# A change to a kernel

A Trainium2 kernel in raw Bass. Each change is traced through the code before it is run; then its result is given, and at the end why.

## The inputs

From the reference program:

~~~python
D_MODEL = 1024
BATCH = 1
SEQ = 256
DEPTH = 2
CHUNK = 64
Q_BLOCK = 128
MLA_HEADS = 8
MLA_NOPE = 64
MLA_ROPE = 32
MLA_V = 64
MLA_Q_RANK = 256
MLA_KV_RANK = 128
ROPE_THETA = 10000.0
CONV_GROUPS = 4
CONV_GROUP_WIDTH = 64
CONV_CH = CONV_GROUPS * CONV_GROUP_WIDTH
CONV_WIDTH = 3
SB_HEADS = 4
SB_HEAD_DIM = 64
SB_WIDTH = SB_HEADS * SB_HEAD_DIM
D_MIX = MLA_HEADS * MLA_V + CONV_CH + SB_WIDTH
IN_SIZES = (MLA_Q_RANK, MLA_KV_RANK, MLA_ROPE,
            CONV_CH, CONV_CH, CONV_CH,
            SB_WIDTH, SB_WIDTH, SB_WIDTH)
IN_COLS = sum(IN_SIZES)
IN_SPLITS = tuple(int(v) for v in np.cumsum(IN_SIZES)[:-1])
PEER_HEADS = 8
PEER_N_KEYS = 128
PEER_N_EXPERTS = PEER_N_KEYS * PEER_N_KEYS
PEER_D_KEY = 256
PEER_HALF = PEER_D_KEY // 2
PEER_TOPK = 16
PEER_TOKEN_BLOCK = 128
LN_EPS = 1e-5
RMS_EPS = 1e-6
DEEPNORM_ALPHA = (2.0 * DEPTH) ** 0.25
DEEPNORM_BETA = (8.0 * DEPTH) ** -0.25
NEG_INF = -1e30
GRID_W = 64
CTX_LEN = 256
HEAD_DIM = 64
N_Q_HEADS = 8
def setup_inputs(seed=0):
    out = dict(first_inputs(seed))
    for name, value in second_inputs(seed + 1).items():
        if name != "x":
            out[name + "_2"] = value
    return out
def setup_inputs(seed=0):
    import zlib
    import numpy as np
    out = dict(_drawn_inputs(seed))
    spreads = {}
    factors = {'q_norm_g': 8.0,
     'kv_norm_g': 8.0,
     'norm_pre_mix_2': 2.801,
     'norm_post_mix_2': 2.749,
     'norm_post_ffn_2': 2.94,
     'sink_2': 64.0}
    for name, (base, spread) in spreads.items():
        noise = np.random.default_rng([zlib.crc32(name.encode()), seed]).standard_normal(out[name].shape)
        drawn = base * np.exp(spread * noise) if base else spread * noise
        out[name] = __import__('jax').numpy.asarray(drawn.astype(out[name].dtype))
    for name, factor in factors.items():
        out[name] = (out[name] * factor).astype(out[name].dtype)
    return out
~~~

## The kernel

This version passes the check below. Parts that the changes do not touch are left out, as marked.

~~~python
import itertools
import math
from contextlib import ExitStack
import numpy as np
import concourse.bass as bass
from concourse import mybir
P = 128
D = 1024
DC = D // P
S = 256
NT = S // P
LAYERS = 2
# ... lines 13 to 32 left out
CONST = {}
# ... lines 34 to 76 left out
def network(nc, d, out):
# ... lines 78 to 80 left out
    with ctx:
        ctx.enter_context(nc.allow_non_contiguous_dma(reason="small vectors and column blocks of weights"))
        def sb(name, shape, dt=f32):
            return ctx.enter_context(nc.sbuf_tensor(name, shape, dt))
        def sem(name):
            return ctx.enter_context(nc.semaphore(name))
        NW, WC = 3, 2048
        WIDE = 36
        NS = 9
        NR = NS - 3
        K_ = sb("consts", [P, NCONST])
        X = sb("X", [P, NT, D])
        XC = sb("XC", [P, NT, D])
        XN = sb("XN", [P, NT, D])
        HT = sb("HT", [P, DC, S])
        HN = sb("HN", [P, D])
        W = sb("W", [P, NW, WC])
        RING = sb("RING", [P, NR, D])
        ACC = sb("ACC", [P, D])
# ... lines 100 to 106 stand in the diff
        MC = sb("MC", [P, 4, MODC])
        KC0 = sb("KC0", [P, 4, S])
        VC0 = sb("VC0", [P, NT, P])
# ... lines 110 to 115 left out
        MV = sb("MV", [P, NT, 2])
# ... lines 117 to 119 left out
        RSD = sb("RSD", [P, NT, 2])
# ... lines 121 to 128 left out
        ACTS = sb("ACTS", [P, PICKS])
        POS = sb("POS", [P, NT], i32)
        WK = sb("WORK", [P, 16384])
        def const(name):
            lo, hi = CONST[name]
            return K_[:, lo:hi]
        ident = const("ident")
# ... lines 136 to 158 left out
        LTT = carve(12800, 3 * S).rearrange("p (c s) -> p c s", c=3)
# ... lines 160 to 188 left out
        LTTB = carve(7716, 3 * P).rearrange("p (c s) -> p c s", c=3)
        QT1B = carve(6916, 1024).rearrange("p (h s) -> p h s", h=H1)
        PQB = carve(5124, 2048).rearrange("p (u s) -> p u s", u=SETS)
        DIAG = carve(5124, 3072).rearrange("p (k n) -> p k n", k=24)
# ... lines 193 to 196 left out
        SLOT = [RING[:, s, :] for s in range(NR)] + [carve(16384 - (NS - s) * D, D) for s in range(NR, NS)]
# ... lines 198 to 206 left out
        for who, nb in (("l", 4), ("c", 2)):
            at = 8704
# ... lines 209 to 221 left out
        filled = sem("filled")
        emptied = {"V": sem("emptied_by_vector"), "A": sem("emptied_by_scalar")}
        w_landed = [sem(f"w_landed{i}") for i in range(2 * NW)]
        w_passed = sem("w_passed")
        v_step, a_step = sem("v_step"), sem("a_step")
# ... lines 227 to 233 stand in the diff
        marks = {}
# ... lines 235 to 250 left out
        def landed(n):
            if n < WIDE:
                return w_landed[place(n)], 16 * (n // (2 * NW) + 1)
# ... lines 254 to 259 stand in the diff
            return marks[kind, p]
        banks, order = {}, []
        by_count = {"V": 0, "A": 0}
        def wait_full(eng, name):
            n = banks[name][0]
            eng.wait_ge(filled, n + 1)
            return BK[n % RB]
        def wait_empty(eng, *names):
            for name in names:
                _, by, count = banks[name]
                eng.wait_ge(emptied[by], count)
# ... lines 271 to 275 left out
        GATES = {("b0", 0): (0, 1), ("b1", 0): (3, 1), ("c0", 1): (0, 2), ("c0", 2): (3, 4), ("l1", 1): (3, 4)}
# ... lines 277 to 287 left out
        def _(pe):
            passed = [0]
            chunks = []
            def open_bank(name, by):
                n = len(order)
                if n >= RB:
                    wait_empty(pe, order[n - RB])
                by_count[by] += 1
                banks[name] = (n, by, by_count[by])
                order.append(name)
                return BK[n % RB]
            def weight(src):
                n = len(chunks)
                k, cols = src.shape[1], src.shape[2]
                at = place(n)
# ... lines 303 to 309 left out
            def last_read(mm, closing):
                if closing:
                    mm.then_inc(filled, 1)
                    chunks[-1]["free"] = (filled, closing)
                else:
                    passed[0] += 1
                    mm.then_inc(w_passed, 1)
# ... lines 317 to 327 stand in the diff
                    mm = pe.transpose(b[0:rows, j * P:(j + 1) * P], a, ident)
                mm.then_inc(filled, 1)
            def cols_of(w_, c0, n, k=DC):
# ... lines 331 to 349 left out
            def ada(p, aw, whos, groups, beside=None):
                nw = len(whos)
                src = aw.rearrange("(k p) n -> p k n", p=P)
                groups = list(groups)
                for kind, q in columns_order(groups):
                    half = groups.index(q) % 2
                    if kind == "mr":
                        at = group_column(q)
# ... lines 358 to 367 left out
                    if q < 8:
                        b = open_bank(("mc", p, q), "A")
                        for j in range(4):
                            mm = pe.matmul(b[:, j * nw:(j + 1) * nw], ROWT[:, half, j * P:(j + 1) * P],
                                           const("who")[:, whos[0]:whos[-1] + 1], start=True, stop=True)
                        mm.then_inc(filled, 1)
                        continue
# ... lines 375 to 381 stand in the diff
                    transposes(("hT", p, i, c2), by[c2 % 2],
# ... lines 383 to 385 left out
            def block1(l):
# ... lines 387 to 390 left out
                def wch(c0, n):
                    return weight(win[:, :, c0:c0 + n])
                w = wch(0, 256)
# ... lines 394 to 400 stand in the diff
                pe.wait_ge(mark("lat", p), 1)
                transposes(("lt", p, 0), "V", [LNQ[:, t, j * P:(j + 1) * P] for j in range(2) for t in range(NT)])
                transposes(("lt", p, 1), "V", [LNQ[:, t, QR:QR + P] for t in range(NT)])
                wait_empty(pe, ("sq", p), ("sk", p))
                for i, (kt, qt) in enumerate(((0, 0), (1, 1), (0, 1))):
# ... lines 406 to 409 left out
                    mm.then_inc(filled, 1)
                w = weight(d["w_uq"][l].rearrange("(k p) n -> p k n", p=P))
                wait_empty(pe, ("lt", p, 0), ("lt", p, 1))
                for t in range(NT):
                    for j, (c0, n) in enumerate(((0, 5 * QK), (5 * QK, 3 * QK))):
# ... lines 415 to 420 left out
                        else:
                            mm.then_inc(filled, 1)
# ... lines 423 to 477 left out
                for t in range(NT):
                    b = open_bank(("mo", p, t), "V")
                    for h in range(H1):
                        for kt in range(t + 1):
                            at = t * 1024 + (h * (t + 1) + kt) * P
                            mm = pe.matmul(b[:, h * VD:(h + 1) * VD], PT1[:, at:at + P], V1[:, kt, h, :],
                                           start=(kt == 0), stop=(kt == t))
                    mm.then_inc(filled, 1)
# ... lines 486 to 491 left out
                for j in range(4):
                    w = weight(wo[:, :, j * 256:(j + 1) * 256])
# ... lines 494 to 500 stand in the diff
                for i in range(4):
# ... lines 502 to 509 left out
                def scores(t, i):
# ... lines 511 to 515 left out
                    mm.then_inc(filled, 1)
# ... lines 517 to 522 left out
            def by_halves(name, by, src, t, tokens, columns):
                b = open_bank(name, by)
                T = slice(t * P, (t + 1) * P)
# ... lines 526 to 539 left out
            def tile1(l, t):
                p, q = f"b{l}", (f"b{l}", t)
                aw = d["ada_w"][l]
                T = slice(t * P, (t + 1) * P)
# ... lines 544 to 549 left out
                win = d["w_in"][l].rearrange("(k p) n -> p k n", p=P)
                by_halves(("in", q, 0), "A", win[:, :, 0:416], t, [(0, 416)], [])
# ... lines 552 to 558 stand in the diff
                for i, (kt, qt) in enumerate(((0, 0),) if t == 0 else ((1, 1), (0, 1))):
                    b = open_bank(("z", q, i), "A")
# ... lines 561 to 563 left out
                    mm.then_inc(filled, 1)
                w = weight(d["w_uq"][l].rearrange("(k p) n -> p k n", p=P))
                wait_empty(pe, ("lt", q))
                for j, (c0, n) in enumerate(((0, 5 * QK), (5 * QK, 3 * QK))):
# ... lines 568 to 572 left out
                    else:
                        mm.then_inc(filled, 1)
# ... lines 575 to 609 left out
                mm.then_inc(filled, 1)
# ... lines 611 to 616 left out
                for h in range(H1):
                    for kt in range(t + 1):
                        at = (h * (t + 1) + kt) * P
                        mm = pe.matmul(b[:, h * VD:(h + 1) * VD], PT1B[:, at:at + P], V1B[:, kt, h, :],
                                       start=(kt == 0), stop=(kt == t))
                mm.then_inc(filled, 1)
# ... lines 623 to 625 left out
                transposes(("cT", q, 1), "A", [XN[:, t, c * P:(c + 1) * P] for c in (4, 5)])
                wait_empty(pe, ("cT", q, 0), ("cT", q, 1))
# ... lines 628 to 634 stand in the diff
                lifted(1)
# ... lines 636 to 641 left out
                def scores(i):
# ... lines 643 to 647 left out
                    mm.then_inc(filled, 1)
# ... lines 649 to 658 left out
                for i, k in enumerate(picks):
                    g = gather(ls, ts, 1, k)
                    pe.wait_ge(rows_in[g % NS], 16 * (g // NS + 1))
                    for hf in range(2):
                        mm = pe.matmul(bs[hf][:, :], DIAG[:, i, :], SLOT[g % NS][:, hf * 512:(hf + 1) * 512],
                                       start=(i == 0), stop=(i == len(picks) - 1))
                        if hf == 0 and i == len(picks) - 1:
                            mm.then_inc(filled, 1)
                    mm.then_inc(slots_passed, 1)
                pe.matmul(bs[1][0:1, 0:1], ident[0:1, 0:1], ident[0:1, 1:2], start=False, stop=True, skip_group_check=True).then_inc(filled, 1)
            def block2(p, l, who, kv_only=False):
                S2, PT2, WB = S2_[who], PT2_[who], WB_[who]
# ... lines 671 to 677 stand in the diff
                at = {"q0": 0, "q1": 256, "kv": 512, "u0": 768, "u1": 1024}
                for i, name in enumerate(todo):
                    w = weight(win[:, :, at[name]:at[name] + 256])
# ... lines 681 to 684 left out
                if not kv_only:
# ... lines 686 to 690 left out
                    for c in range(4):
# ... lines 692 to 695 left out
                        mm.then_inc(filled, 1)
# ... lines 697 to 786 left out
                for j in range(4):
                    w = weight(wo[:, :, j * 256:(j + 1) * 256])
                    if j == 0:
                        wait_empty(pe, ("fo", p, 0), ("fo", p, 1), *[("cT", p, i) for i in range(2) if who == "c"])
# ... lines 791 to 799 stand in the diff
                    bs = []
                    for g, src in enumerate((wg, wu)):
                        w = weight(src[:, :, c * 256:(c + 1) * 256])
                        if c == 0 and g == 0:
                            wait_hT(p, 2)
                        for j in range(2):
# ... lines 806 to 811 left out
                            if g == 1 and j == 0:
                                mm.then_inc(filled, 1)
# ... lines 814 to 817 left out
                for c in range(NF // 2):
                    w = weight(wd[c])
                    for t in range(NT):
                        for hf in range(2):
# ... lines 822 to 825 left out
                            if c == NF // 2 - 1 and (t, hf) != (1, 1):
                                mm.then_inc(filled, 1)
# ... lines 828 to 831 left out
            pe.wait_ge(mark("cact", "all"), 1)
# ... lines 833 to 856 stand in the diff
                    pass
        @block.sync
        def _(sp):
            early = CONST["who"][1]
            sp.dma_start(K_[:, 0:early], d["consts"][:, 0:early]).then_inc(ident_in, 16)
# ... lines 862 to 865 left out
            for e in stream:
                if e is chunks[2 * NW]:
                    sp.dma_start(X[:, :, :], d["x"][0].rearrange("(t p) n -> p t n", p=P)).then_inc(x_loaded, 16)
                if e is chunks[12]:
                    sp.dma_start(K_[:, early:NCONST], d["consts"][:, early:NCONST]).then_inc(consts_in, 16)
                if e is chunks[8 * NW]:
                    sp.dma_start(XC[:, :, :], d["ctx_2"][0].rearrange("(t p) n -> p t n", p=P)).then_inc(ctx_loaded, 16)
                if "dst" in e:
                    n = e["n"]
                    if held_before(n) >= 0:
                        sp.wait_ge(*chunks[held_before(n)]["free"])
                    sp.dma_start(e["dst"], e["src"]).then_inc(landed(n)[0], 16)
                else:
                    if e["after"]:
                        sp.wait_ge(*e["after"])
                    for dst, src in e["pairs"]:
                        sp.dma_start(dst, src).then_inc(e["landed"], 16)
            sp.wait_ge(mark("xu", "l1"), 2 * NT)
            sp.dma_start(out[0].rearrange("(t p) n -> p t n", p=P), X[:, :, :]).then_inc(stored, 16)
            sp.wait_ge(stored, 16)
        @block.gpsimd
        def _(gp):
            gp.wait_ge(mark("cleared", "all"), 1)
            for s, (a, pq, pk, cw) in enumerate((("ada_b", "q_norm_g", "kv_norm_g", "conv_w"),) * 2):
                gp.dma_start(CIN[0:48, s, :], d[a][s].rearrange("(r c) -> r c", c=P)).then_inc(vectors, 16)
                gp.dma_start(CIN[48:50, s, :], d[pq][s].rearrange("(r c) -> r c", c=P)).then_inc(vectors, 16)
                gp.dma_start(CIN[50:51, s, :], d[pk][s].rearrange("(r c) -> r c", c=P)).then_inc(vectors, 16)
                gp.dma_start(CIN[51:57, s, :], d[cw][s].rearrange("w (r c) -> (w r) c", c=P)).then_inc(vectors, 16)
            for s in range(2):
                gp.dma_start(CIN[0:48, 2 + s, :], d["b_ada_2"][s].rearrange("(r c) -> r c", c=P)).then_inc(vectors, 16)
                gp.dma_start(CIN[48:56, 2 + s, :], d["norm_pre_mix_2"][s].rearrange("(r c) -> r c", c=P)).then_inc(vectors, 16)
# ... lines 897 to 902 stand in the diff
            for l in range(LAYERS):
                for t in range(NT):
                    for table in range(2):
                        rows = d[("peer_u", "peer_v")[table]].rearrange("l e n -> (l e) n")
                        for k in range(PICKS):
                            g = gather(l, t, table, k)
                            if table == 0 and k % GP == 0:
                                gp.wait_ge(mark("routed", f"b{l}"), t * GROUPS + k // GP + 1)
                            if g >= NS:
                                gp.wait_ge(*given_back(g - NS))
                            if g < NR:
                                gp.wait_ge(*[e for e in stream if "dst" in e][WIDE - NW + g // 2]["free"])
# ... lines 915 to 917 left out
        def stepper(eng, chain):
            n, last = {}, [None]
            def do(ins, s=chain):
                n[s.name] = n.get(s.name, 0) + 1
                ins.then_inc(s, 1)
                last[0] = (s, n[s.name])
            def settle():
                eng.wait_ge(*last[0])
# ... lines 926 to 929 left out
        def _(act):
            do, settle, n = stepper(act, a_step)
            A = act.activation
            def free(name, ins):
                do(ins, emptied["A"])
                assert n[emptied["A"].name] == banks[name][2] and banks[name][1] == "A", name
            def copy(name, out_, src=None, scale=1.0):
                b = wait_full(act, name)
                free(name, A(out_, b[:, :] if src is None else src(b), ACT.Copy, scale=scale))
# ... lines 939 to 951 left out
            def modulate(p, i, chunks=(1, 3)):
                m, sh = MODS[p], (0 if i == 0 else 16)
                for c2 in chunks:
                    b = wait_full(act, ("hT", p, i, c2))
                    for j in range(2):
                        c = 2 * c2 + j
                        ins = A(HT[:, c, :], b[:, j * S:(j + 1) * S], ACT.Identity,
                                bias=MC[:, m, sh + c:sh + c + 1], scale=MC[:, m, sh + 8 + c:sh + 9 + c])
                        free(("hT", p, i, c2), ins) if j else do(ins)
            def ada(p, whos, groups):
                nw, groups = len(whos), list(groups)
                for kind, q in columns_order(groups):
# ... lines 964 to 968 left out
                             lambda b: b[:, 0:4 * nw].rearrange("p (u n) -> p n u", n=nw))
# ... lines 970 to 976 stand in the diff
                    pass
            def block1(l):
# ... lines 979 to 1014 left out
                for t in range(NT):
                    act.wait_ge(mark("smax", p), t + 1)
                    w = (t + 1) * P
                    for h in range(H1):
                        s_ = S1[:, t * 1024 + h * w:t * 1024 + (h + 1) * w]
                        ins = A(s_, s_, ACT.Exp, bias=MX8[:, t, h:h + 1], accum_out=SUM8[:, t, h:h + 1])
# ... lines 1021 to 1048 left out
            def tile1(l, t):
                p, q = f"b{l}", (f"b{l}", t)
                T = slice(t * P, (t + 1) * P)
                m, steps = MODS[p], 4 * t
                def lifted(i):
                    sh = 16 * i
                    for hf in range(2):
                        b = wait_full(act, ("hT", q, i, hf))
                        for j in range(4):
                            c = 4 * hf + j
                            ins = A(HT[:, c, T], b[:, j * P:(j + 1) * P], ACT.Identity,
                                    bias=MC[:, m, sh + c:sh + c + 1], scale=MC[:, m, sh + 8 + c:sh + 9 + c])
# ... lines 1061 to 1078 left out
                for j in range(3):
                    ins = A(LTTB[:, j, :], b[:, j * P:(j + 1) * P], ACT.Copy, scale=COLV[:, l, 48 + j:49 + j])
# ... lines 1081 to 1107 left out
                for h in range(H1):
                    s_ = S1B[:, h * w:(h + 1) * w]
                    ins = A(s_, s_, ACT.Exp, bias=MX8[:, t, h:h + 1], accum_out=SUM8[:, t, h:h + 1])
# ... lines 1111 to 1134 left out
                for i, k in enumerate(BY_PE[ls, ts]):
                    ins = A(DIAG[:, i, :], ident, ACT.Copy, scale=ACTS[:, k:k + 1])
# ... lines 1137 to 1244 left out
            c0 = block2("c0", 0, "c")
# ... lines 1246 to 1250 left out
            all_of(ada("b0", [0], FIRST))
# ... lines 1252 to 1260 stand in the diff
            gelu(0, 0)
            next(c0)
            all_of(ada("b1", [0], SECOND))
# ... lines 1264 to 1276 left out
            act.wait_ge(mark("xu", "c0"), 2)
# ... lines 1278 to 1284 left out
        def _(ve):
            do, settle, n = stepper(ve, v_step)
            def free(name, ins):
                do(ins, emptied["V"])
                assert n[emptied["V"].name] == banks[name][2] and banks[name][1] == "V", name
# ... lines 1290 to 1299 stand in the diff
                    do(ve.bn_aggr(MV[:, t, :], parts[:, t, :, :]))
                settle()
                do(ve.tensor_tensor(VE[:, :, 0], MV[:, :, 0], MV[:, :, 0], ALU.mult))
# ... lines 1303 to 1322 left out
            def normalise(p, i, src, eps, rms, dst, done):
                stats(p, i, src, eps, rms)
                for t in range(NT):
                    if rms:
                        ins = ve.tensor_scalar(dst[:, t, :], src[:, t, :], RSD[:, t, 0:1], None, ALU.mult)
                    else:
                        ins = ve.tensor_scalar(dst[:, t, :], src[:, t, :], MV[:, t, 0:1], RSD[:, t, 0:1],
# ... lines 1330 to 1332 left out
            def modulate(p, i):
                m, sh = MODS[p], (0 if i == 0 else 16)
                for c2 in (0, 2):
                    b = wait_full(ve, ("hT", p, i, c2))
                    for j in range(2):
                        c = 2 * c2 + j
                        ins = ve.tensor_scalar(HT[:, c, :], b[:, j * S:(j + 1) * S], MC[:, m, sh + 8 + c:sh + 9 + c],
# ... lines 1340 to 1459 left out
            def dots(p, l, t, rounds):
# ... lines 1461 to 1469 left out
            def sums(l, t, rounds):
                k0, nr = rounds
                for k in range(PER * k0, PER * (k0 + nr)):
# ... lines 1473 to 1479 left out
                    if k < 2:
                        ins = ve.tensor_scalar(acc, SLOT[g % NS], ACTS[:, k:k + 1], None, ALU.mult)
                    else:
                        ins = ve.scalar_tensor_tensor(out=acc, in0=SLOT[g % NS], scalar=ACTS[:, k:k + 1], in1=acc,
                                                      op0=ALU.mult, op1=ALU.add)
                    ins.then_inc(slots_free, 1)
            def stage(l, t, table, plan):
                p = f"b{l}"
                if table == 0 and (l or t):
                    do(ve.tensor_copy(HB[:, :], HN[:, :]))
                    settle()
                for k in range(ROUNDS):
                    sums(l, t, (k, 1)) if table else dots(p, l, t, (k, 1))
                    for step in plan.get(k, ()):
                        next(step, None)
                ve.wait_ge(slots_free, vector_done(gather(l, t, table + 1, 0)))
                if table == 0:
                    do(ve.tensor_copy(ACTS[:, 0:1], ACTS[:, 0:1]), mark("dots", p))
                    softmax_weights(p, t)
                    ve.wait_ge(mark("gelu", p), t + 1)
                    do(ve.tensor_tensor(ACTS[:, :], ACTS[:, :], GW[:, t, :], ALU.mult), mark("weighed", p))
                    settle()
                    return
                if (l, t) in SHARED:
                    q = ("b1", SHARED.index((l, t)))
                    for hf in range(2):
                        b = wait_full(ve, ("sum", q, hf))
                        c = slice(hf * 512, (hf + 1) * 512)
                        free(("sum", q, hf), ve.tensor_tensor(ACC[:, c], ACC[:, c], b[:, :], ALU.add))
                    settle()
                do(ve.tensor_tensor(HB[:, :], HB[:, :], ACC[:, :], ALU.add))
                settle()
                do(ve.tensor_tensor(HB[:, :], HB[:, :], GA[:, GATES[p, 0][1], :], ALU.mult))
                settle()
                do(ve.scalar_tensor_tensor(out=X[:, t, :], in0=X[:, t, :], scalar=ALPHA, in1=HB[:, :],
                                           op0=ALU.mult, op1=ALU.add))
                settle()
                moments(p, t)
# ... lines 1518 to 1525 left out
            def inverse(p, t, both=False):
                std_seen[p] += 1
                ve.wait_ge(mark("std", p), std_seen[p])
# ... lines 1529 to 1542 stand in the diff
                do(ve.tensor_scalar(XN[:, t, :], X[:, t, :], MV[:, t, 0:1], RSD[:, t, 0:1], ALU.subtract, ALU.mult),
                   mark("y", p))
            def tile1(l, t):
                p, q = f"b{l}", (f"b{l}", t)
# ... lines 1547 to 1553 stand in the diff
                    do(ve.memset(SKZB, 0.0), mark("zeroed", p))
                    finish_mod(p, p, l, 0, False, 0)
# ... lines 1556 to 1642 left out
                free(("mo", q), ve.tensor_tensor(XN[:, t, 0:512].rearrange("p (h n) -> p h n", h=H1),
                                                 b[:, :].rearrange("p (h n) -> p h n", h=H1),
                                                 RS8[:, t, :].unsqueeze(2).to_broadcast([P, H1, VD]), ALU.mult))
# ... lines 1646 to 1654 stand in the diff
                    c = slice(hf * 512, (hf + 1) * 512)
                    free(("mx", q, hf), ve.tensor_tensor(XN[:, t, c], b[:, :], GA[:, gs[0], c], ALU.mult))
                settle()
                do(ve.scalar_tensor_tensor(out=X[:, t, :], in0=X[:, t, :], scalar=ALPHA, in1=XN[:, t, :], op0=ALU.mult, op1=ALU.add))
# ... lines 1659 to 1665 stand in the diff
                yield
# ... lines 1667 to 1670 left out
            def block1(l):
                p = f"b{l}"
                gs = GATES[p, 0]
                if l == 0:
                    ve.wait_ge(x_loaded, 16)
                normalise(p, 1, X, LN_EPS, False, XN, mark("y", p))
# ... lines 1677 to 1691 stand in the diff
                b = wait_full(ve, ("ch", p))
                free(("ch", p), ve.tensor_tensor(UU[:, :, 2:S + 2], two(b[:, :]), CC, ALU.mult))
# ... lines 1694 to 1729 left out
                for j in range(2):
                    ins = ve.tensor_scalar(LTT[:, j, :], b[:, j * S:(j + 1) * S], COLV[:, l, 48 + j:49 + j], None, ALU.mult)
# ... lines 1732 to 1797 left out
                for t in range(NT):
                    b = wait_full(ve, ("mo", p, t))
                    free(("mo", p, t), ve.tensor_tensor(XN[:, t, 0:512].rearrange("p (h n) -> p h n", h=H1),
                                                        b[:, :].rearrange("p (h n) -> p h n", h=H1),
# ... lines 1802 to 1808 stand in the diff
                    b = wait_full(ve, ("mx", p, j))
                    c = slice(j * 256, (j + 1) * 256)
# ... lines 1811 to 1819 left out
                for _ in route(p, l, 0, 0):
                    pass
# ... lines 1822 to 1828 stand in the diff
                stage(l, 0, 0, every)
                for _ in choices:
# ... lines 1831 to 1863 stand in the diff
                do(ve.reciprocal(RSD[:, :, 0], SD[:, :, 0]))
                settle()
            def rows_over_root(p, i):
                inverse_root(p, i)
                for t in range(NT):
                    ins = ve.tensor_scalar(XN[:, t, :], X[:, t, :], RSD[:, t, 0:1], None, ALU.mult)
                    do(ins, mark("y", p)) if t else do(ins)
                settle()
            def block2(p, l, who, kv_only=False):
# ... lines 1873 to 1875 left out
                if who == "c":
                    for half in range(1 if kv_only else 2):
# ... lines 1878 to 1884 stand in the diff
                    do(ve.memset(WB, 0.0), mark("zero", p))
                if p == "c0":
# ... lines 1887 to 2039 left out
                else:
                    wait_empty(ve, *names)
                    residual(4, gs[1])
                yield
# ... lines 2044 to 2050 stand in the diff
                    for _ in s:
                        pass
            c0, c1 = block2("c0", 0, "c"), block2("c1", 1, "c", kv_only=True)
            block1(0)
            stage(0, 0, 1, {k: [c0] for k in (0, 3, 5, 10, 16, 20, 22, 26, 30)})
            for t in range(NT):
                a = tile1(1, t)
                stage(t, 1 - t, 0, {k: [a] for k in (0, 1, 4, 11, 12, 14, 16, 17, 19, 23, 28)})
                stage(t, 1 - t, 1, {**{k: [a] for k in (0, 1)}, **{8 + (23 * i) // 20: [a] for i in range(5 * GROUPS)}})
                finish(a)
# ... lines 2061 to 2085 left out
~~~

## The check

Each version is built for the chip and then run in the instruction-level simulator with its race detector on. The run must end, and the outputs must be finite and agree with the reference within bounds. A version can fail by a data race, a semaphore race, a deadlock, NaN or inf, wrong values, a read of memory that it has not written, or a refusal by the build. The simulator fills memory that was never written with NaN and refuses most reads of bytes that still belong to an earlier tile.

## Change 1, to the kernel above

~~~diff
--- before.py
+++ after.py
@@ -100,7 +100,7 @@
         JUNK = ACC[:, :].bitcast(bf16).rearrange("p (e n) -> p e n", e=2)
         GA = sb("GA", [P, 5, D])
         ROWT = sb("ROWT", [P, 2, 512])
-        ROWS = sb("ROWS", [P, 2, D])
+        ROWM = sb("ROWM", [P, D])
         COLV = sb("COLV", [P, 5, P])
         CACT = sb("CACT", [P, DC, 32])
         CR = sb("CR", [P, 3, MODC])
@@ -227,7 +227,7 @@
         ident_in, consts_in, conditions = sem("ident_in"), sem("consts_in"), sem("conditions")
         x_loaded, ctx_loaded = sem("x_loaded"), sem("ctx_loaded")
         vectors = sem("vectors")
-        rows_landed, rows_read = sem("rows_landed"), sem("rows_read")
+        row_vectors, rows_landed, wide_rows = sem("row_vectors"), sem("rows_landed"), sem("wide_rows")
         slots_free, slots_passed = sem("slots_free"), sem("slots_passed")
         rows_in = [sem(f"gathered{i}") for i in range(NS)]
         stored = sem("stored")
@@ -254,6 +254,9 @@
             return w_landed[place(n)], 16 * (WIDE // (2 * NW) + (n - WIDE) // NW + 1)
         def held_before(n):
             return n - 2 * NW if n < WIDE + NW else n - NW
+        ROW_AT = {"ada_1": 0, "ada_2": 2, "ln1_g": 4, "ln1_b": 6, "ln2_g": 8, "ln2_b": 10, "ada2_1": 12, "ada2_2": 14,
+                  "post_mix": 16, "post_ffn": 18}
+        NROWS = 20
         def mark(kind, p):
             if (kind, p) not in marks:
                 marks[kind, p] = sem(f"{kind}_{p}")
@@ -317,11 +320,14 @@
                     chunks[-1]["free"] = (w_passed, passed[0])
             def load(pairs, landed, after=None):
                 stream.append({"pairs": pairs, "landed": landed, "after": after})
-            nrows = [0]
-            def load_rows(a, b):
-                load([(ROWS[:, 0, :], a.partition_broadcast(P)), (ROWS[:, 1, :], b.partition_broadcast(P))],
-                     rows_landed, (rows_read, nrows[0]) if nrows[0] else None)
-                nrows[0] += 1
+            def spread_into(b, kind, l, hf, start):
+                r = ROW_AT[kind] + l
+                return pe.matmul(b[:, :], ident[0:NROWS, r:r + 1].to_broadcast([NROWS, P]), ROWM[0:NROWS, hf * 512:(hf + 1) * 512],
+                                 start=start, stop=True)
+            def spread(name, kind, l):
+                for hf in range(2):
+                    b = open_bank((*name, hf), "V")
+                    spread_into(b, kind, l, hf, True).then_inc(filled, 1)
             def transposes(name, by, parts, rows=P):
                 b = open_bank(name, by)
                 for j, a in enumerate(parts):
@@ -375,7 +381,9 @@
                     for who in (u for u in whos if (p, u) in GATES):
                         b = open_bank(("ga", p, who, (q - 8) // 2, q % 2), "A")
                         pe.matmul(b[:, :], const("who")[:, who:who + 1].to_broadcast([P, P]), ROWT[:, half, :],
-                                  start=True, stop=True).then_inc(filled, 1)
+                                  start=True, stop=False)
+                        spread_into(b, ("ada_" if p[0] == "b" else "ada2_") + "12"[(q - 8) // 2], int(p[1]), q % 2, False)\
+                            .then_inc(filled, 1)
             def modulated(p, i, ny, by="VA"):
                 pe.wait_ge(mark("y", p), ny)
                 for c2 in range(4):
@@ -394,7 +402,6 @@
                 wait_hT(p, 0)
                 by_tokens(("ql", p), "A", w, 256, HT)
                 by_tokens(("kl", p), "A", wch(256, 160), 160, HT)
-                load_rows(d["ada_b"][l][2 * D:3 * D], d["ada_b"][l][5 * D:6 * D])
                 for name, c0, by in (("cb", 416, "A"), ("cc", 672, "A"), ("ch", 928, "V"), ("sq", 1184, "A"), ("sk", 1440, "A")):
                     by_columns((name, p), by, wch(c0, 256), HT)
                 by_tokens(("sv", p), "A", wch(1696, 256), 256, HT)
@@ -494,7 +501,6 @@
                     if j == 0:
                         wait_empty(pe, *[("cT", p, i) for i in range(3)])
                     by_tokens(("mx", p, j), "V", w, 256, HT)
-                load_rows(d["ln1_g"][l], d["ln1_b"][l])
                 ada(p, aw, [0], SECOND)
                 modulated(p, 2, 2)
                 pe.wait_ge(mark("skn", p), 32)
@@ -552,7 +558,6 @@
                 by_halves(("in", q, 1), "A", win[:, :, 416:928], t, [], [0, 128, 256, 384])
                 by_halves(("in", q, 2), "A", win[:, :, 928:1440], t, [], [0, 128, 256, 384])
                 by_halves(("in", q, 3), "A", win[:, :, 1440:1952], t, [(256, 256)], [0, 128])
-                load_rows(d["ada_b"][l][2 * D:3 * D], d["ada_b"][l][5 * D:6 * D])
                 pe.wait_ge(mark("lat", p), t + 1)
                 transposes(("lt", q), "A", [LNQB[:, j * P:(j + 1) * P] for j in range(3)])
                 wait_empty(pe, ("in", q, 3))
@@ -628,7 +633,8 @@
                 pe.wait_ge(mark("conv", p), t + 1)
                 for hf in range(2):
                     by_halves(("mx", q, hf), "V", wo[:, :, hf * 512:(hf + 1) * 512], t, [(0, 512)], [])
-                load_rows(d["ln1_g"][l], d["ln1_b"][l])
+                spread(("ln1", p, t, 0), "ln1_g", l)
+                spread(("ln1", p, t, 1), "ln1_b", l)
                 load([(SKNB[:, :, 0, :], d["peer_k1"][l].rearrange("h n d -> n h d")),
                       (SKNB[:, :, 1, :], d["peer_k2"][l].rearrange("h n d -> n h d"))],
                      mark("skn", p), (filled, len(order)))
@@ -671,7 +677,6 @@
                 V, VA = ("V", "VA") if who == "l" else ("A", "AA")
                 if p == "l1":
                     ada("l1", d["w_ada_2"][1], [1], GATE2)
-                    load_rows(d["b_ada_2"][1][5 * D:6 * D], d["norm_post_ffn_2"][1])
                 modulated(p, 0, 1, VA)
                 win = d["w_in_2"][l].rearrange("(k p) n -> p k n", p=P)
                 todo = ["kv"] if kv_only else ["q0", "q1", "kv", "u0", "u1"]
@@ -791,9 +796,10 @@
                     by_tokens(("mx", p, j), V, w, 256, HT)
                 if p == "l0":
                     ada("l1", d["w_ada_2"][1], [1], GATE1)
-                    load_rows(d["b_ada_2"][1][2 * D:3 * D], d["norm_post_mix_2"][1])
                 yield
                 modulated(p, 2, 2, VA)
+                if who == "l":
+                    spread(("post", "l1", l), ("post_mix", "post_ffn")[l], 1)
                 wg = d["w_gate_2"][l].rearrange("(k p) n -> p k n", p=P)
                 wu = d["w_up_2"][l].rearrange("(k p) n -> p k n", p=P)
                 for c in range(NF // 2):
@@ -833,24 +839,29 @@
             ada("b0", d["ada_w"][0], [0], FIRST)
             pe.wait_ge(vectors, 16 * 17)
             transposes(("col", 0), "A", [CIN[:, s, :] for s in range(4)])
+            pe.wait_ge(row_vectors, 16 * 10)
             block1(0)
             ada("c0", d["w_ada_2"][0], [1, 2], FIRST + SECOND + GATE1 + GATE2, beside=lambda i: gather(0, 0, 0, 6 * i + 8))
-            load_rows(d["b_ada_2"][0][2 * D:3 * D], d["b_ada_2"][0][5 * D:6 * D])
             ada("b1", d["ada_w"][1], [0], FIRST, beside=lambda i: gather(0, 0, 0, 10 * i + 64))
-            load_rows(d["norm_post_mix_2"][0], d["norm_post_ffn_2"][0])
+            spread(("post", "c0", 0), "post_mix", 0)
+            spread(("post", "c0", 1), "post_ffn", 0)
             c0 = block2("c0", 0, "c")
             next(c0)
             ada("b1", d["ada_w"][1], [0], SECOND)
-            load_rows(d["ln2_g"][0], d["ln2_b"][0])
+            spread(("ln2", "b0", 0, 0), "ln2_g", 0)
+            spread(("ln2", "b0", 0, 1), "ln2_b", 0)
             tile1(1, 0)
-            load_rows(d["ln2_g"][0], d["ln2_b"][0])
+            spread(("ln2", "b0", 1, 0), "ln2_g", 0)
+            spread(("ln2", "b0", 1, 1), "ln2_b", 0)
             tile1(1, 1)
-            load_rows(d["ln2_g"][1], d["ln2_b"][1])
+            spread(("ln2", "b1", 0, 0), "ln2_g", 1)
+            spread(("ln2", "b1", 0, 1), "ln2_b", 1)
             for _ in c0:
                 pass
             for _ in block2("c1", 1, "c", kv_only=True):
                 pass
-            load_rows(d["ln2_g"][1], d["ln2_b"][1])
+            load([(HN[:, :], d["ln2_g"][1].partition_broadcast(P)), (GA[:, 3, :], d["ln2_b"][1].partition_broadcast(P))],
+                 rows_landed, (mark("dots", "b1"), 2))
             ada("l1", d["w_ada_2"][1], [1], SECOND, beside=lambda i: gather(1, 1, 1, PICKS - 6))
             for p, l in (("l0", 0), ("l1", 1)):
                 for _ in block2(p, l, "l"):
@@ -897,6 +908,13 @@
                 gp.dma_start(CIN[56:64, 2 + s, :], d["norm_pre_ffn_2"][s].rearrange("(r c) -> r c", c=P)).then_inc(vectors, 16)
                 gp.dma_start(SINK[:, s, :], d["sink_2"][s].partition_broadcast(P)).then_inc(vectors, 16)
             gp.dma_start(POS[:, :], d["positions"][0].rearrange("(t p) -> p t", p=P)).then_inc(vectors, 16)
+            for name, (src, c0) in {"ada_1": ("ada_b", 2 * D), "ada_2": ("ada_b", 5 * D), "ln1_g": ("ln1_g", 0), "ln1_b": ("ln1_b", 0),
+                                    "ln2_g": ("ln2_g", 0), "ln2_b": ("ln2_b", 0), "ada2_1": ("b_ada_2", 2 * D),
+                                    "ada2_2": ("b_ada_2", 5 * D), "post_mix": ("norm_post_mix_2", 0),
+                                    "post_ffn": ("norm_post_ffn_2", 0)}.items():
+                gp.dma_start(ROWM[ROW_AT[name]:ROW_AT[name] + 2, :], d[src][:, c0:c0 + D]).then_inc(row_vectors, 16)
+            gp.dma_start(HN[:, :], d["ln1_g"][0].partition_broadcast(P)).then_inc(wide_rows, 16)
+            gp.dma_start(ACC[:, :], d["ln1_b"][0].partition_broadcast(P)).then_inc(wide_rows, 16)
             gp.wait_ge(filled, banks["mx", "b0", 3][0] + 1)
             for e, keys in enumerate((d["peer_k1"], d["peer_k2"])):
                 gp.dma_start(SKN[:, :, e, :], keys[0].rearrange("h n d -> n h d")).then_inc(mark("skn", "b0"), 16)
@@ -970,7 +988,12 @@
                     else:
                         for who in (u for u in whos if (p, u) in GATES):
                             at = GATES[p, who][(q - 8) // 2]
-                            copy(("ga", p, who, (q - 8) // 2, q % 2), GA[:, at, (q % 2) * 512:(q % 2 + 1) * 512])
+                            name, dst = ("ga", p, who, (q - 8) // 2, q % 2), GA[:, at, (q % 2) * 512:(q % 2 + 1) * 512]
+                            if p[0] == "b":
+                                b = wait_full(act, name)
+                                free(name, A(dst, b[:, :], ACT.Identity, bias=const("one")))
+                            else:
+                                copy(name, dst)
                     yield
             def all_of(steps):
                 for _ in steps:
@@ -1252,9 +1275,6 @@
             copy(("col", 0), COLV[:, 0:4, :], lambda b: b[:, :].rearrange("p (s c) -> p s c", s=4))
             block1(0)
             early = ada("c0", [1, 2], FIRST + SECOND + GATE1 + GATE2)
-            for _ in range(22):
-                next(early)
-            act.wait_ge(mark("gated", "b0"), 1)
             all_of(early)
             weigh(0, 0)
             all_of(ada("b1", [0], FIRST))
@@ -1290,10 +1310,6 @@
             def copy(name, out_, src=None):
                 b = wait_full(ve, name)
                 free(name, ve.tensor_copy(out_, b[:, :] if src is None else src(b)))
-            nrows = [0]
-            def rows_here():
-                nrows[0] += 1
-                ve.wait_ge(rows_landed, 32 * nrows[0])
             def mean_squares(p, parts):
                 settle()
                 for t in range(NT):
@@ -1529,14 +1545,24 @@
                 c = slice(0, 2 if both else 1)
                 do(ve.reciprocal(RSD[:, t, c], SD[:, t, c]))
                 settle()
-            def scaled_rows(p, t):
+            def scaled_rows(kind, p, t):
                 inverse(p, t)
-                rows_here()
-                do(ve.scalar_tensor_tensor(out=X[:, t, :], in0=X[:, t, :], scalar=MV[:, t, 0:1], in1=ROWS[:, 0, :],
+                for i, scalar in enumerate((MV, RSD)):
+                    for hf in range(2):
+                        c = slice(hf * 512, (hf + 1) * 512)
+                        b = wait_full(ve, (kind, p, t, i, hf))
+                        free((kind, p, t, i, hf), ve.scalar_tensor_tensor(
+                            out=X[:, t, c], in0=X[:, t, c], scalar=scalar[:, t, 0:1], in1=b[:, :],
+                            op0=(ALU.subtract, ALU.mult)[i], op1=(ALU.mult, ALU.add)[i]))
+                    settle()
+            def scaled_last(p, t):
+                inverse(p, t)
+                ve.wait_ge(rows_landed, 32)
+                do(ve.scalar_tensor_tensor(out=X[:, t, :], in0=X[:, t, :], scalar=MV[:, t, 0:1], in1=HN[:, :],
                                            op0=ALU.subtract, op1=ALU.mult))
                 settle()
-                do(ve.scalar_tensor_tensor(out=X[:, t, :], in0=X[:, t, :], scalar=RSD[:, t, 0:1], in1=ROWS[:, 1, :],
-                                           op0=ALU.mult, op1=ALU.add), rows_read)
+                do(ve.scalar_tensor_tensor(out=X[:, t, :], in0=X[:, t, :], scalar=RSD[:, t, 0:1], in1=GA[:, 3, :],
+                                           op0=ALU.mult, op1=ALU.add), mark("last_rows", "b1"))
                 settle()
             def standard(p, t):
                 inverse(p, t)
@@ -1547,7 +1573,7 @@
                 gs = GATES[p, 0]
                 T = slice(t * P, (t + 1) * P)
                 w, n = (t + 1) * 512, (t + 1) * P
-                scaled_rows(f"b{l - 1}", t)
+                scaled_rows("ln2", f"b{l - 1}", t)
                 moments(p, t)
                 if t == 0:
                     do(ve.memset(UUB[:, :, 0:2], 0.0))
@@ -1646,9 +1672,6 @@
                 settle()
                 do(ve.tensor_copy(RTB[:, 2:3], RTB[:, 2:3]), mark("co", p))
                 wait_empty(ve, *[("ga", p, 0, t, hf) for hf in range(2)])
-                rows_here()
-                g = GA[:, gs[t], :]
-                do(ve.scalar_tensor_tensor(out=g, in0=g, scalar=1.0, in1=ROWS[:, t, :], op0=ALU.add, op1=ALU.add), rows_read)
                 yield
                 for hf in range(2):
                     b = wait_full(ve, ("mx", q, hf))
@@ -1659,7 +1682,7 @@
                 settle()
                 moments(p, t)
                 yield
-                scaled_rows(p, t)
+                scaled_rows("ln1", p, t)
                 moments(p, t)
                 if t == 0:
                     finish_mod(p, p, l, 1, False, 0)
@@ -1677,15 +1700,9 @@
                 if l == 0:
                     wait_empty(ve, ("col", 0))
                 finish_mod(p, p, l, 0, False, 0)
-                def finish_gate(half, bias, s):
-                    wait_empty(ve, *[("ga", p, 0, half, hf) for hf in range(2)])
-                    g = GA[:, gs[half], :]
-                    do(ve.scalar_tensor_tensor(out=g, in0=g, scalar=1.0, in1=bias, op0=ALU.add, op1=ALU.add), s)
                 do(ve.memset(UU[:, :, 0:2], 0.0))
                 do(ve.memset(SKZ, 0.0), mark("zero", p))
                 modulate(p, 0)
-                rows_here()
-                do(ve.tensor_copy(GA[:, 4, :], ROWS[:, 1, :]))
                 if l == 0:
                     angles()
                 wait_empty(ve, ("cb", p), ("cc", p))
@@ -1802,7 +1819,7 @@
                                                         RS8[:, t, :].unsqueeze(2).to_broadcast([P, H1, VD]), ALU.mult))
                 settle()
                 do(ve.tensor_copy(RT[:, 0:1], RT[:, 0:1]), mark("co", p))
-                finish_gate(0, ROWS[:, 0, :], rows_read)
+                wait_empty(ve, *[("ga", p, 0, 0, hf) for hf in range(2)])
                 for i in (0, 2):
                     copy(("cT", p, i), HT[:, (0, 0, 6)[i]:(0, 0, 6)[i] + 2, :], lambda b: two(b[:, :]))
                 for j in range(4):
@@ -1822,7 +1839,7 @@
                 ve.wait_ge(mark("first", p), 1)
                 choices = (step for t, g in [(0, 1), (0, 2), (0, 3)] + [(1, g) for g in range(GROUPS)] for step in route(p, l, t, g))
                 def gate():
-                    finish_gate(1, GA[:, 4, :], mark("gated", p))
+                    wait_empty(ve, *[("ga", p, 0, 1, hf) for hf in range(2)])
                     yield
                 every = {k: [choices] * (1 + k % 2) for k in range(ROUNDS)}
                 every[15] = [choices] * 2 + [gate()]
@@ -1831,33 +1848,32 @@
                     pass
             def layer_norm(p, i, parts=None):
                 stats(p, i, X, LN_EPS, False, parts)
-                rows_here()
-                for t in range(NT):
-                    do(ve.scalar_tensor_tensor(out=X[:, t, :], in0=X[:, t, :], scalar=MV[:, t, 0:1], in1=ROWS[:, 0, :],
+                ve.wait_ge(wide_rows, 32)
+                for t in range(NT):
+                    do(ve.scalar_tensor_tensor(out=X[:, t, :], in0=X[:, t, :], scalar=MV[:, t, 0:1], in1=HN[:, :],
                                                op0=ALU.subtract, op1=ALU.mult))
                 settle()
                 for t in range(NT):
-                    do(ve.scalar_tensor_tensor(out=X[:, t, :], in0=X[:, t, :], scalar=RSD[:, t, 0:1], in1=ROWS[:, 1, :],
-                                               op0=ALU.mult, op1=ALU.add), rows_read if t == NT - 1 else v_step)
+                    do(ve.scalar_tensor_tensor(out=X[:, t, :], in0=X[:, t, :], scalar=RSD[:, t, 0:1], in1=ACC[:, :],
+                                               op0=ALU.mult, op1=ALU.add))
                 settle()
             def gate_rows(p, whos):
                 gates = [GATES[p, u] for u in whos]
                 wait_empty(ve, *[("ga", p, u, half, hf) for u in whos for half in range(2) for hf in range(2)])
-                for op in (ALU.add, ALU.mult):
-                    rows_here()
-                    for i, gs in enumerate(gates):
-                        for half in range(2):
-                            do(ve.tensor_tensor(GA[:, gs[half], :], GA[:, gs[half], :], ROWS[:, half, :], op),
-                               rows_read if i == len(gates) - 1 and half else v_step)
-                    settle()
-                    yield
+                for half in range(2):
+                    for hf in range(2):
+                        c = slice(hf * 512, (hf + 1) * 512)
+                        b = wait_full(ve, ("post", p, half, hf))
+                        for i, gs in enumerate(gates):
+                            ins = ve.tensor_tensor(GA[:, gs[half], c], GA[:, gs[half], c], b[:, :], ALU.mult)
+                            free(("post", p, half, hf), ins) if i == len(gates) - 1 else do(ins)
+                settle()
             def gate_row(p, u, half):
                 wait_empty(ve, *[("ga", p, u, half, hf) for hf in range(2)])
-                rows_here()
-                g = GA[:, GATES[p, u][half], :]
-                do(ve.tensor_tensor(g, g, ROWS[:, 0, :], ALU.add))
-                settle()
-                do(ve.tensor_tensor(g, g, ROWS[:, 1, :], ALU.mult), rows_read)
+                for hf in range(2):
+                    g = GA[:, GATES[p, u][half], hf * 512:(hf + 1) * 512]
+                    b = wait_full(ve, ("post", p, half, hf))
+                    free(("post", p, half, hf), ve.tensor_tensor(g, g, b[:, :], ALU.mult))
                 settle()
             def inverse_root(p, i):
                 ve.wait_ge(mark("std", p), i)
@@ -1878,7 +1894,8 @@
                         for q, u in (("c", 2), ("l", 1)):
                             finish_mod(f"{q}{l}", p, 2 + l, half, True, u)
                     if not kv_only:
-                        yield from gate_rows(p, (1, 2))
+                        gate_rows(p, (1, 2))
+                        yield
                 gs = GATES[("c0", 2) if p == "c0" else ("c0", 1) if p == "l0" else ("l1", 1)]
                 do(ve.memset(KZN, 0.0))
                 if not kv_only:
@@ -2044,7 +2061,10 @@
             do(ve.memset(CACT[:, :, :], 0.0))
             do(ve.memset(CIN, 0.0), mark("cleared", "all"))
             def closing(l, t):
-                scaled_rows(f"b{l}", t)
+                if t == 0:
+                    scaled_rows("ln2", f"b{l}", t)
+                else:
+                    scaled_last(f"b{l}", t)
                 yield
             def finish(*steps):
                 for s in steps:
~~~

### Trace

1. Hunks in order.
- `ROWS` [P,2,D] becomes `ROWM` [P,D], which is 4 KiB less per partition. Semaphore `rows_read` goes; `row_vectors` and `wide_rows` come.
- `ROW_AT` maps ten kinds to rows 0..19, with `NROWS = 20`.
- `load_rows` goes. `spread_into` and `spread` broadcast a `ROWM` row into PSUM banks; those that `spread` opens are released by Vector.
- `ada` adds the bias row in PSUM as a second matmul.
- Spreads stand for ln1, ln2 and post rows. One wide load of `ln2_g[1]`, `ln2_b[1]` into `HN` and `GA[:, 3]` remains.
- gpsimd adds ten row DMAs and two wide ones, into `HN` and `ACC`.
- Scalar adds 1.0 through `const("one")` for b gates, and loses 22 `next(early)` calls and the `gated` wait.
- Vector: `scaled_rows`, `layer_norm`, `gate_rows`, `gate_row` are rewritten; `scaled_last` comes; `finish_gate` goes.
- `gate_rows` had two yields. Now one `yield` follows it in `block2`.

2. Row landing. Ten DMAs of +16 give 160, and PE waits `row_vectors` at `16 * 10` before `block1(0)`. Row 18+1 = 19 is the last, inside 0:20. Each DMA writes `ROW_AT[name]` and the next row, so layers 0 and 1 both land. `ada("b0", ..., FIRST)` precedes the wait; where b0's gate groups are issued is left out.

3. Spread operands. Stationary is `ident[0:20, r:r+1]` broadcast to [20,128], moving is [20,512], output is 512 fp32, one bank. Row r is selected on all 128 partitions. In `ada` the first matmul has `start=True, stop=False`, the second `start=False`, same bank and columns. The Trainium skill's PSUM page says a matmul without the first flag adds where the bit is set, and the first has just set all 512 columns. Sum is gate plus bias, as before. For c0, `int(p[1])` = 0 and kind `ada2_1` or `ada2_2` match the old `b_ada_2[0]` slices.

4. Is the +1 kept? b0's gates had `scalar=1.0` in `finish_gate`, b1's in `tile1`; now Identity has bias `const("one")`. Gates of c0 and l1 had only the add of bias, then the mult. Algebra agrees. The constant table and its landing wait are left out.

5. Vector reads of the spread banks. One PSUM input (`in1`), with `X` and the [P,1] scalar in SBUF, is legal. PE opens i=0 hf 0,1 then i=1 hf 0,1, and `scaled_rows` frees in that order. For post c0, halves 0 and 1 match too. `settle` waits for the last `emptied["V"]` count, covering both halves. The calls to `gate_row` are left out.

6. Does dropping the `gated` wait expose a gate row? Scalar's c0 gates go to rows 0,2 and 3,4. Row 4 formerly held the second b0 bias; that copy is removed. Row 0 is read by b0's residual, and Scalar passes its second modulation in `block1(0)` only after the rows derived from it. Row 1 is untouched by c0. No conflict found.

7. Wide rows at the start. `wide_rows` reaches 32 and `layer_norm` waits 32. `ACC` also backs `JUNK`; any use before `layer_norm` is left out. No printed line touches `HN` or `ACC` earlier.

8. Last load. `mark("dots","b1")` reaches 2 after the last dots, which come behind the last copy out of `HN`. Row 3 is b1's first gate, read by `tile1(1, 0)` and `tile1(1, 1)`, both earlier on Vector. `rows_landed` gets 32 from two DMAs. Nothing prints a wait on `last_rows`, but Scalar rewrites row 3 only in l0, after activations that depend on the finished X.

9. Yield count. The driver is unchanged: `stage(0, 0, 1, {k: [c0] for k in (0, 3, 5, 10, 16, 20, 22, 26, 30)})`, nine `next` calls on Vector's c0. Before: call 1 ends after the add, call 2 after the mult, calls 3..9 run seven further segments. Now: call 1 ends after the whole of `gate_rows`, calls 2..9 run eight. The ninth call runs what used to be the tenth segment.

10. Is that tenth segment harmless? The tile loop that follows has no c0 in its plans, so c0 resumes after `tile1(1, 0)` and `tile1(1, 1)`. `GATES[("c0", 2)]` is (3,4) and `GATES[("b1", 0)]` is (3,1): Scalar overwrites row 3 for b1 before `tile1(1, 0)` reads it. So c0's first residual, which reads row 3, must already lie within the old nine calls. The old tenth segment therefore comes after that residual.

11. What follows it is the second RMS norm: it does `ve.wait_ge(mark("std", p), i)`, then writes `XN` with `y`. PE needs that `y` in `modulated(p, 2, 2, VA)`, after its c0 `yield`, and PE resumes c0 only after both tile1 calls. Scalar has `act.wait_ge(mark("xu", "c0"), 2)` after its left-out lines past `next(c0)` and `ada("b1", SECOND)`, evidently past the tiles, so the `std` of that norm likely comes after them.

12. The cycle: Vector in stage(0,0,1) round 30 waits for c0's second `std`. Scalar gives it after tile1. Scalar's and PE's tile1 wait for Vector's `y` and `moments` of tile (1,0), later in Vector's queue. Engines run their own streams in order, so no one moves. The exact segment boundaries lie in omitted lines; a spare harmless segment after the residual would dissolve the cycle.

13. Could the segment be harmless by `next(step, None)`? That only covers an exhausted generator, and c0 still has its MLP and `residual(4, gs[1])` ahead.

14. Weighing. Row values, PSUM groups, bank order and gate-row reuse hold on the printed lines. The generator shift is certain; its effect, a wait that cannot be met, rests on the inference in steps 10 and 11. The forecast is a hang, with a pass the main alternative.

Verdict before the run: it deadlocks (chance of passing: 42 in 100).

### Result

The version deadlocked.

~~~text
DeadlockException: Deadlock detected!
simulate(): machine quiescent with 10 timeline(s) still parked — deadlock:
  Core 0: DVE waits for ACT, ACT waits for DVE.
  Core 0: DVE is stuck at I-13518 (EventSemaphore, just before kernel.py:1327): emptied_by_scalar (Sem102) is 177 and must be >= 265. ACT I-10953 (Activation, kernel.py:1082) would add 1, but comes 9 instructions after I-10943, where ACT is stuck; 173 more instructions would add to it.
  Core 0: ACT is stuck at I-10943 (Activation, kernel.py:969): var_b0 (Sem182) is 4 and must be >= 5. DVE I-13561 (TensorScalarPtr, kernel.py:1541) would add 1, but comes 27 instructions after I-13518, where DVE is stuck; 1 more instruction would add to it.
  Core 0: PE is stuck at I-1787 (EventSemaphore, just before kernel.py:334): y_b1 (Sem151) is 0 and must be >= 1. DVE I-13619 (TensorScalarPtr, kernel.py:1569) would add 1, but comes 63 instructions after I-13518, where DVE is stuck; 3 more instructions would add to it.
  Core 0: PL is stuck at I-7439 (RegisterMove, just before kernel.py:933): slots_free (Sem121) is 252 and must be >= 253. DVE I-13539 (TensorScalarPtr, kernel.py:1499) would add 1, but
~~~

## Trying a fix

Steps 9 and 12 found this. DVE's next pick would lift slots_free from 252 to 253, likely after round 30: the ninth c0 call blocks there. It wants emptied_by_scalar 265, now 177; step 11 guessed std. ACT needs var_b0 5 from DVE's later I-13561. One call must go.

~~~diff
--- before.py
+++ after.py
@@ -2073,5 +2073,5 @@
             c0, c1 = block2("c0", 0, "c"), block2("c1", 1, "c", kv_only=True)
             block1(0)
-            stage(0, 0, 1, {k: [c0] for k in (0, 3, 5, 10, 16, 20, 22, 26, 30)})
+            stage(0, 0, 1, {k: [c0] for k in (0, 5, 10, 16, 20, 22, 26, 30)})
             for t in range(NT):
                 a = tile1(1, t)
~~~

Eight calls now end where the nine calls of the passing version ended, and dropping round 3 keeps every segment after the gate rows at its old round. The segment that waits for 265 moves behind both tiles. The failing run already passed eight calls. The remaining risk is a fault that the deadlock hid: the reuse of GA row 3 and HN for the last rows, the spread banks of later blocks, or a plan in left-out lines. Chance of passing: 76 in 100.

The patched version passed the check.

The pass confirms that one c0 call too many closed the cycle. It does not by itself confirm round 30: `ROUNDS`, `PER` and the picks given to PE are left out, though a `slots_free` of 252 fits 128 picks of the first table and 31 rounds of four. The printed tile loop has no `c0` in its plans, so the last segment does run behind both tiles; the call that runs it is left out, and so is the line of the wait for 265. Nothing was run on a chip. The patch cures the fault and keeps what the change set out to do. A `yield` between the halves in `gate_rows`, taken up with `yield from`, would also restore the count (not run).

## Why change 1 failed

Rule, from the code: each `next` on Vector's c0 generator runs to its next yield, and no segment run inside `stage(0, 0, 1)` may wait for Scalar work that needs something Vector does later. Before the change, the second yield of `gate_rows` used up one call. A chip would hang too (not run): the Trainium skill's page on debugging hangs lists unsatisfiable semaphore waits as a cause.

The trace in hindsight. Step 9 decided it. Step 11 picked the wrong wait: it has the ninth call stop at `ve.wait_ge(mark("std", p), i)`, where the message shows a wait for `emptied_by_scalar`. Step 12 repeats it with "Vector in stage(0,0,1) round 30 waits for c0's second `std`". It also has Scalar wait for "`moments` of tile (1,0)"; the message names `var_b0`, a mark of block b0 and not of layer 1's tile. The printed `stage` ends with `moments(p, t)`, so `stage(0, 0, 1)` itself has work on b0 still to do behind the blocked call. Its claim for PE holds, `y_b1` being 0. Steps 10 to 12 inferred segment boundaries from left-out lines. The failing run settles the doubt of step 12: no spare harmless segment stood there. The pass of the patched version supports the row, bank and gate checks in simulation.

To carry over. When a change removes a yield from a generator that another stage advances by a fixed list of rounds, recount the calls, and check whether any call now enters a segment that waits for another engine's work which itself needs something later in this engine's stream.
